# A change to a kernel

A Trainium2 kernel in raw Bass. Each change is traced through the code before it is run; then its result is given, and at the end why.

## The inputs

From the reference program:

~~~python
D_MODEL = 1024
BATCH = 1
SEQ = 256
DEPTH = 1
DEC_BATCH = 1
DEC_SEQ = 64
PAST_LEN = 512
CHUNK = 64
HEAD_DIM = 64
MIX_DIM = D_MODEL
ATT_DIM = MIX_DIM // 2
N_HEADS = ATT_DIM // HEAD_DIM
N_KV_HEADS = max(1, N_HEADS // 4)
Q_PER_KV = N_HEADS // N_KV_HEADS
KV_DIM = N_KV_HEADS * HEAD_DIM
CONV_DIM = MIX_DIM - ATT_DIM
CONV_W = 3
WINDOW = 128
WIN_CHUNKS = WINDOW // CHUNK
IN_DIM = ATT_DIM + 2 * KV_DIM + 3 * CONV_DIM
SPLITS = (ATT_DIM, ATT_DIM + KV_DIM, ATT_DIM + 2 * KV_DIM,
          ATT_DIM + 2 * KV_DIM + CONV_DIM, ATT_DIM + 2 * KV_DIM + 2 * CONV_DIM)
N_EXPERTS = 32
TOP_K = 4
D_FF = D_MODEL
SWIGLU_LIMIT = 7.0
SWIGLU_ALPHA = 1.702
ROW_BLOCK = 128
EPS = 1e-6
NEG = -1e30
kernel_name = 'hybrid_swa_sink_shortconv_moe_stream_step'
_drawn_inputs = setup_inputs
def setup_inputs(seed: int = 0) -> dict:
    key = jax.random.key(seed)
    ks = jax.random.split(key, 19)
    win_cache = min(WINDOW, PAST_LEN)
    def nrm(k, shape, scale=1.0):
        return jax.random.normal(k, shape, jnp.float32) * scale
    return {
        'x_prompt': nrm(ks[0], (BATCH, SEQ, D_MODEL)),
        'x_sample': nrm(ks[1], (DEC_BATCH, DEC_SEQ, D_MODEL)),
        'cache_k': nrm(ks[2], (DEPTH, DEC_BATCH, win_cache, N_KV_HEADS, HEAD_DIM)),
        'cache_v': nrm(ks[3], (DEPTH, DEC_BATCH, win_cache, N_KV_HEADS, HEAD_DIM)),
        'state_conv': nrm(ks[4], (DEPTH, DEC_BATCH, CONV_W - 1, CONV_DIM)),
        'norm1_g': 1.0 + nrm(ks[5], (DEPTH, D_MODEL), 0.1),
        'w_in': nrm(ks[6], (DEPTH, D_MODEL, IN_DIM), D_MODEL ** -0.5),
        'q_norm_g': 1.0 + nrm(ks[7], (DEPTH, HEAD_DIM), 0.1),
        'k_norm_g': 1.0 + nrm(ks[8], (DEPTH, HEAD_DIM), 0.1),
        'sinks': nrm(ks[9], (DEPTH, N_HEADS), 1.0),
        'conv_w': nrm(ks[10], (DEPTH, CONV_W, CONV_DIM), CONV_W ** -0.5),
        'w_out': nrm(ks[11], (DEPTH, MIX_DIM, D_MODEL), MIX_DIM ** -0.5),
        'norm2_g': 1.0 + nrm(ks[12], (DEPTH, D_MODEL), 0.1),
        'w_router': nrm(ks[13], (DEPTH, D_MODEL, N_EXPERTS), D_MODEL ** -0.5),
        'b_router': nrm(ks[14], (DEPTH, N_EXPERTS), 0.01),
        'w_gu': nrm(ks[15], (DEPTH, N_EXPERTS, D_MODEL, 2 * D_FF), D_MODEL ** -0.5),
        'b_gu': nrm(ks[16], (DEPTH, N_EXPERTS, 2 * D_FF), 0.01),
        'w_down': nrm(ks[17], (DEPTH, N_EXPERTS, D_FF, D_MODEL), D_FF ** -0.5),
        'b_down': nrm(ks[18], (DEPTH, N_EXPERTS, D_MODEL), 0.01),
    }
def setup_inputs(seed=0):
    import zlib
    import numpy as np
    out = dict(_drawn_inputs(seed))
    spreads = {}
    factors = {'q_norm_g': 2.719, 'sinks': 8.0, 'b_gu': 8.0, 'b_down': 8.0}
    for name, (base, spread) in spreads.items():
        noise = np.random.default_rng([zlib.crc32(name.encode()), seed]).standard_normal(out[name].shape)
        drawn = base * np.exp(spread * noise) if base else spread * noise
        out[name] = __import__('jax').numpy.asarray(drawn.astype(out[name].dtype))
    for name, factor in factors.items():
        out[name] = (out[name] * factor).astype(out[name].dtype)
    return out
~~~

## The kernel

This version passes the check below. Parts that the changes do not touch are left out, as marked.

~~~python
from contextlib import ExitStack
import concourse.bass as bass
from concourse import mybir
ALU = mybir.AluOpType
ACT = mybir.ActivationFunctionType
AX = mybir.AxisListType
F32 = mybir.dt.float32
F32R = mybir.dt.float32r
I32 = mybir.dt.int32
P = 128
CHUNK = 64
HEAD_DIM = 64
TOP_K = 4
EPS = 1e-6
LIMIT = 7.0
ALPHA = 1.702
CAP = 64
NO_LOGIT = 3.0e38
def hybrid_layer_kernel(nc, x_prompt, x_sample, cache_k, cache_v, state_conv, norm1_g, w_in, q_norm_g,
                        k_norm_g, sinks, conv_w, w_out, norm2_g, w_router, b_router, w_gu, b_gu,
                        w_down, b_down, y_prompt, y_sample, new_k_prompt, new_v_prompt,
                        new_conv_prompt, new_k_sample, new_v_sample, new_conv_sample):
    SEQ, D = x_prompt.shape[1:]
    DEC = x_sample.shape[1]
    IN_DIM = w_in.shape[2]
    NH = sinks.shape[1]
    NKV = cache_k.shape[3]
    KV = NKV * HEAD_DIM
    ATT = NH * HEAD_DIM
    CONV = conv_w.shape[2]
    CW = conv_w.shape[1]
    WIN = cache_k.shape[2]
    NE = w_router.shape[2]
    FF = w_down.shape[2]
    KT = D // P
    FT = FF // P
    CT = CONV // P
    TOK = SEQ + DEC
    NT = 3
    TT = [(0, P), (P, P), (2 * P, DEC)]
    HALF = D // 2
    QT = ATT // P
    NCH = TOK // CHUNK
    SAMPLE = NCH - 1
    MIX = (ATT + CONV) // P
    QKV = ATT + 2 * KV
    PAIRS = NE // 2
    ROUNDS = -(-TOK // CAP)
    FLAT = 2 * FF
    GUC, DNC = KT, FT * D // FLAT
    CH = GUC + DNC
    FPC = FLAT // D
    RAW, SPLIT = 8, 4
# ... lines 54 to 57 left out
    with ctx:
        def sb(name, shape, dt=F32):
            return ctx.enter_context(nc.sbuf_tensor(name, shape, dt))
        class Region:
            def __init__(self, name, size):
                sb(name, [P, size // 4])
                self.base = nc.sbuf_base - size
                self.size, self.name = size, name
                self.at = 0
            def put(self, name, *shape, dt=F32, at=None, rows=P):
                size = 4
                for d in shape:
                    size *= d
                at = self.at if at is None else at
                assert at % 32 == 0 and at + size <= self.size, (self.name, name, at + size)
                self.at = at + -(-size // 32) * 32
                return nc.alloc_sbuf_tensor_at(name, [rows, *shape], dt, offset=self.base + at)
        def sem(name):
            return ctx.enter_context(nc.semaphore(name))
        ps = ctx.enter_context(nc.psum_tensor("ps", [P, 8, 512], F32))
        V_G1, V_CONV, V_QG, V_KG = 0, KT, KT + CW * CT, KT + CW * CT + 1
        V_STATE = V_KG + 1
        NV = V_STATE + (CW - 1) * CT
# ... lines 81 to 107 left out
        work_region = Region("work_region", 46144)
        xhl = work_region.put("xhl", 2, KT, 2 * CAP, dt=F32R)
        he = work_region.put("he", FT, 2 * CAP, dt=F32R)
        ge = work_region.put("ge", FT, CAP, at=work_region.at - FT * 2 * CAP * 4)
        sg = work_region.put("sg", FT, CAP)
        y_hi = work_region.put("y_hi", 2, D, dt=F32R)
        b_dn = work_region.put("b_dn", D, rows=NE)
        y_lo = work_region.put("y_lo", 2, D, dt=F32R, at=work_region.at - D * 4)
        ohT = work_region.put("ohT", 2, NT * P, dt=F32R)
        gu_sb = work_region.put("gu_sb", FLAT)
        ue = work_region.put("ue", FT, CAP)
        oh = work_region.put("oh", NT, 2, 2, CAP)
        w_o = work_region.put("w_o", MIX, D, at=0)
        bias_rows = work_region.put("bias_rows", 2 * FF, rows=NE)
        UW = SEQ + DEC + 2 * (CW - 1)
        uT = work_region.put("uT", CT, UW)
        ident = sb("ident", [P, P])
        ones = sb("ones", [P, P])
        before = sb("before", [P, P])
# ... lines 127 to 158 left out
        gate_row = sb("gate_row", [P, 2])
# ... lines 160 to 190 left out
        oh_ready, oh_turned, ohT_ready = sem("oh_ready"), sem("oh_turned"), sem("ohT_ready")
# ... lines 192 to 194 left out
        gu_copied, folded = sem("gu_copied"), sem("folded")
        g_biased, g_ready, u_biased, u_clipped, sig_ready, gs_ready, h_ready2, hh_ready, he_ready = (
            sem(n) for n in ("g_biased", "g_ready", "u_biased", "u_clipped", "sig_ready", "gs_ready",
                             "hidden_ready", "hh_ready", "he_ready"))
        yh_ready, yl_ready = sem("yh_ready"), sem("yl_ready")
        scattered, added = sem("scattered"), sem("added")
        rows_moved, round_set = sem("rows_moved"), sem("round_set")
        y_ready = sem("y_ready")
        B_VEC = 5
        XT_BANK = [(0, 1), (2, 3), (4,)]
        QK_BANK = [3, 4, 5, 0, 1]
        V_BANK = 2
        SS_BANK = [6, 7]
        BCH_BANK = [3, 4, 5]
        SC = ps[:, 6:8, :].rearrange("p a (b k) -> p (a b) k", b=2)
        PT = ps[:, 0:2, :]
        AO = ps[:, 2, 0:256]
        KO = ps[:, 2, 256:512].rearrange("p (a n) -> p a n", a=2)
        OUT_BANK = [(3, 4), (5, 6), (7, 2)]
        LG = ps[:, 3:3 + NT, 0:NE]
        RK = ps[:, 6, 0:(NT + 1) * NE].rearrange("p (t e) -> p t e", t=NT + 1)
        GU = ps[:, 0:4, :]
        XE = ps[:, 0:2, :].rearrange("p a (k c) -> p (a k) c", c=2 * CAP)
        TU = ps[:, 4:6, :].rearrange("p a (f c) -> p a f c", c=CAP)
        OT = ps[:, 4:6, :]
        Y = ps[:, 6:8, :].rearrange("p a n -> p (a n)")
        gu_dram = w_gu.rearrange("l e (k p) f -> (l e) k p f", p=P)
        dn_dram = w_down.rearrange("l e (m a p) n -> (l e) m p a n", a=FPC, p=P)
        LAST = CH * NE + DNC
        class Chunk:
# ... lines 225 to 244 left out
        AHEAD = [SPLIT - 1, SPLIT]
        EARLY = SPLIT - 1
        def ahead(par, nxt):
            return range(AHEAD[par]) if nxt != NE else range(GUC, GUC + AHEAD[par])
        class LateChunk:
            def __init__(self, n, e, c):
                self.e, self.raw, self.split = e, c % RAW, c % SPLIT
                self.nth = CH * n + c
                self.reload = self.resplit = True
                full = CH * NE // RAW
                self.arrivals = (n - NE) * 2 + full + c // RAW + 1 if self.raw < CH - RAW else n - NE + full + 1
                self.free_raw = self.nth - RAW + 1 if c >= RAW else CH * n
                self.free_split = self.nth - SPLIT + 1
                self.c = c
        def slot(ring, q):
            return ring[:, (q - DNC) % RAW, :]
        in_dram = w_in.rearrange("l (k p) n -> p (l k) n", p=P)
        def key_window(c):
            if c == SAMPLE:
                return 0, WIN + DEC
            first = max(0, c - WIN // CHUNK)
            return (first % 2) * CHUNK, (c + 1 - first) * CHUNK
        def further_rounds(eng, step, each_round=None):
            eng.wait_ge(counts_ready, 2)
            top = eng.value_load(most_i[0:1, 0:1], min_val=0, max_val=TOK)
# ... lines 270 to 283 left out
        def _(sp):
            def load(ch):
                if ch.reload:
                    sp.wait_ge(split_done, ch.free_raw)
                if ch.c < GUC:
                    src, dst = gu_dram[ch.e, ch.c], slot(raw, ch.raw)
                else:
                    src = dn_dram[ch.e, ch.c - GUC]
                    dst = slot(raw, ch.raw).rearrange("p (a n) -> p a n", a=FPC)
                sp.dma_start(dst, src).then_inc(raw_in[ch.raw], 16)
            def step_loads(e, which=range(CH)):
                for c in which:
                    ch = Chunk(e, c)
                    if c >= GUC:
                        ch.e = ch.e - 1
                    load(ch)
# ... lines 300 to 322 left out
            def again(n, e):
                for c in range(CH):
                    load(LateChunk(n, e, c))
# ... lines 326 to 365 left out
        def _(pe):
# ... lines 367 to 380 left out
            def turn_biases():
                pe.wait_ge(bias_in, 16)
                for f in range(2 * FT):
                    last = nc.tensor.transpose(ps[:, 6, f * NE:(f + 1) * NE], bias_rows[:, f * P:(f + 1) * P],
                                               ident[0:NE, 0:NE])
                last.then_inc(bias_turned, 1)
            pe.wait_ge(xnT_ready, len(TT) + 2)
            pe.wait_ge(wqkv_in, 16)
            def sum_squares(i):
                pe.wait_ge(qk_squared, i + 1)
                if i == 0:
                    pe.wait_ge(heads_set, 5)
                if i < 2:
                    pe.wait_ge(bias_ready, 1)
                else:
                    pe.wait_ge(head_std, i - 1)
                mm(ps[:, SS_BANK[i % 2], 0:TOK], head_ones[:, :], qk_sq[:, i, :], start=True, stop=True
                   ).then_inc(head_ss, 1)
# ... lines 399 to 433 left out
            def key_tiles(c):
                off, n = key_window(c)
                parts = [(0, off, min(P, off + n))]
                if off + n > P:
                    parts.append((1, 0, off + n - P))
                return parts
            def turn_probs(c):
                pe.wait_ge(probs_ready, c + 1)
                if c >= 1:
                    pe.wait_ge(probsT_ready, c)
                if c == 0:
                    pe.wait_ge(qk_ready, 1 + QT)
                for b in range(4):
                    for tile, _, k1 in key_tiles(c):
                        last = nc.tensor.transpose(PT[0:k1, tile, b * P:(b + 1) * P],
                                                   probs[:, b, tile * P:tile * P + k1], ident[:, :])
                last.then_inc(probs_turned, 1)
# ... lines 451 to 469 left out
            def turn_keys():
                pe.wait_ge(v_ready, 2)
                nc.tensor.transpose(KO[:, 0, :], kT[:, SEQ - WIN:SEQ], ident[:, :])
                nc.tensor.transpose(KO[0:DEC, 1, :], kT[:, SEQ:TOK], ident[:, :]).then_inc(k_turned, 1)
# ... lines 474 to 510 left out
            def project_out(t, halves=(0, 1)):
                t0, n = TT[t]
                if t == 0:
                    pe.wait_ge(att_mixed, NCH)
                    pe.wait_ge(conv_mixed, CT)
                for half in halves:
                    for j in range(MIX):
                        last = mm(ps[0:n, OUT_BANK[t][half], :], mixT[:, j, t0:t0 + n],
                                  w_o[:, j, half * HALF:(half + 1) * HALF], start=(j == 0), stop=(j == MIX - 1))
                    last.then_inc(out_done, 1)
# ... lines 521 to 547 left out
            def gather(i, tiles=range(KT)):
                if 0 in tiles:
                    pe.wait_ge(oh_ready, i + 1)
                for k in tiles:
                    for t, (_, m) in enumerate(TT):
                        last = mm(XE[:, k, :], hn[0:m, t, k * P:(k + 1) * P], oh[0:m, t, :, 0, :],
                                  start=(t == 0), stop=(t == NT - 1))
                if KT - 1 in tiles:
                    last.then_inc(gathered, 1)
            def gate_up(chunks, s, between=None):
                for k, ch in enumerate(chunks):
                    pe.wait_ge(split_done, ch.nth + 1)
                    for w in (w_hi, w_lo):
                        for n in range(FLAT // 512):
                            last = mm(GU[:, n, :], xhl[:, s, k, :], w[:, ch.split, n * 512:(n + 1) * 512],
                                      start=(k == 0 and w is w_hi), stop=(k == KT - 1 and w is w_lo),
                                      skip_group_check=True)
                    last.then_inc(chunk_used, 1)
                    if between:
                        between(k)
            def down(n, chunks, between=None):
                pe.wait_ge(he_ready, n + 1)
                for m, ch in enumerate(chunks):
                    pe.wait_ge(split_done, ch.nth + 1)
                    for a in range(FPC):
                        for half in range(2):
                            cols = slice(half * HALF, (half + 1) * HALF)
                            w_cols = slice(a * D + half * HALF, a * D + (half + 1) * HALF)
                            for w in (w_hi, w_lo):
                                last = mm(Y[:, cols], he[:, FPC * m + a, :], w[:, ch.split, w_cols],
                                          start=(m == 0 and a == 0 and w is w_hi),
                                          stop=(m == DNC - 1 and a == FPC - 1 and w is w_lo),
                                          skip_group_check=True)
                    last.then_inc(chunk_used, 1)
                    if between:
                        between(m)
            def fold_gu(n, tiles=range(2 * FT)):
                if 0 in tiles:
                    pe.wait_ge(gu_copied, n + 1)
                for f in tiles:
                    last = mm(TU[:, f // FT, f % FT, :], gu_sb[:, f * P:(f + 1) * P], fold[:, :],
                              start=True, stop=True)
                if 2 * FT - 1 in tiles:
                    last.then_inc(folded, 1)
            def turn_oh(i, experts=(0, 1)):
                pe.wait_ge(oh_ready, i + 1)
                for s in experts:
                    for t in range(NT):
                        nc.tensor.transpose(OT[:, s, t * P:(t + 1) * P],
                                            oh[:, t, s, :, :].rearrange("p a c -> p (a c)"), ident[:, :])
                    for t in range(NT):
                        last = mm(OT[:, s, NT * P:NT * P + 1], oh[:, t, s, :, :].rearrange("p a c -> p (a c)"),
                                  gate_col[:, t, s:s + 1], start=(t == 0), stop=(t == NT - 1))
                last.then_inc(oh_turned, 1)
            def scatter(i, u, experts=(0, 1)):
                t, half = u // 2, u % 2
                if u == 0:
                    pe.wait_ge(ohT_ready, i + 1)
                if u >= 2:
                    pe.wait_ge(added, 2 * NT * i + u - 1)
                for s in experts:
                    for y in (y_hi, y_lo):
                        last = mm(ps[:, 6 + half, :], ohT[:, s, t * P:(t + 1) * P],
                                  y[:, s, half * HALF:(half + 1) * HALF],
                                  start=(s == 0 and y is y_hi), stop=(s == experts[-1] and y is y_lo))
                last.then_inc(scattered, 1)
            def chunks_of(e, which):
                return [Chunk(e, c) for c in which]
            def spread_b_down(k):
                u = k - 1
                if u == 0:
                    pe.wait_ge(gatesT_ready, 1)
                    pe.wait_ge(b_down_in, 16)
                if 0 <= u < 2 * NT:
                    t, half = u // 2, u % 2
                    t0, m = t * P, TT[t][1]
                    if u >= 2:
                        pe.wait_ge(b_added, u - 1)
                    mm(ps[0:m, 6 + half, :], gatesT[:, t0:t0 + m], b_dn[:, half * HALF:(half + 1) * HALF],
                       start=True, stop=True).then_inc(b_spread, 1)
            def even(i, e, step):
                def fold_last(k):
                    if k == 0:
                        pe.wait_ge(ohT_ready, i)
                    if k < 4:
                        fold_gu(e - 1, range(4 * k, 4 * k + 4))
                def fold_this(m):
                    if m == 1:
                        pe.wait_ge(u_biased, e)
                        fold_gu(e, range(FT))
                    if m == 2:
                        fold_gu(e, range(FT, 2 * FT))
                first = isinstance(i, int) and i == 0
                if not first:
                    pe.wait_ge(gu_copied, e)
                pe.wait_ge(xl_ready, i + 1)
                gate_up(chunks_of(step, range(GUC)), 0, spread_b_down if first else fold_last)
                if not first:
                    pe.wait_ge(yl_ready, e - 1)
                    down(e - 1, chunks_of(step, range(GUC, CH)), fold_this)
            def odd(i, e, step, last=False):
                def scatter_and_turn(k):
                    if not isinstance(i, int) or i > 0:
                        if k == 1:
                            pe.wait_ge(yl_ready, e - 1)
                        if 1 <= k <= 2 * NT:
                            scatter(i - 1, k - 1)
                    if k == GUC - 1:
                        pe.wait_ge(u_biased, e)
                        turn_oh(i)
                def gather_next(m):
                    if m == 1:
                        pe.wait_ge(gu_copied, e + 1)
                        gather(i + 1, range(KT // 2))
                    if m == 2:
                        gather(i + 1, range(KT // 2, KT))
                pe.wait_ge(gu_copied, e)
                gate_up(chunks_of(step, range(GUC)), 1, scatter_and_turn)
                if not isinstance(i, int) or i > 0:
                    pe.wait_ge(added, 2 * NT * i)
                else:
                    pe.wait_ge(b_added, 2 * NT)
                down(e - 1, chunks_of(step, range(GUC, CH)), None if last else gather_next)
            gather(0)
            pe.wait_ge(rank_ready, 1)
            for t in range(NT):
# ... lines 674 to 680 left out
                odd(i, 2 * i + 1, (i, 1))
            even(PAIRS - 1, NE - 2, NE - 2)
            odd(PAIRS - 1, NE - 1, NE - 1, last=True)
            pe.wait_ge(ohT_ready, PAIRS)
            fold_gu(NE - 1)
            pe.wait_ge(yl_ready, NE - 1)
            down(NE - 1, chunks_of(NE, range(GUC, CH)))
            pe.wait_ge(yl_ready, NE)
            for u in range(2 * NT):
                scatter(PAIRS - 1, u)
            def again(n, e):
                i = n - NE + PAIRS
                pe.wait_ge(added, 2 * NT * i)
                gather(i)
                turn_oh(i, (0,))
                pe.wait_ge(xl_ready, i + 1)
                gate_up([LateChunk(n, e, c) for c in range(GUC)], 0)
                pe.wait_ge(ohT_ready, i + 1)
                fold_gu(n)
                down(n, [LateChunk(n, e, c) for c in range(GUC, CH)])
                pe.wait_ge(yl_ready, n + 1)
                for u in range(2 * NT):
                    scatter(i, u, (0,))
            further_rounds(pe, again)
        @block.scalar
        def _(act):
            A = nc.scalar.activation
            rows = vec_rows
            act.dma_start(rows[V_G1:V_G1 + KT, :], norm1_g.rearrange("l (k p) -> (l k) p", p=P)).then_inc(vec_in, 16)
            act.dma_start(rows[V_CONV:V_CONV + CW * CT, :],
                           conv_w.rearrange("l w (c p) -> (l w c) p", p=P)).then_inc(vec_in, 16)
            for g in range(2):
                half = slice(g * HEAD_DIM, (g + 1) * HEAD_DIM)
                act.dma_start(rows[V_QG:V_QG + 1, half], q_norm_g).then_inc(vec_in, 16)
                act.dma_start(rows[V_KG:V_KG + 1, half], k_norm_g).then_inc(vec_in, 16)
            act.dma_start(rows[V_STATE:NV, :],
                           state_conv.rearrange("l b r (c p) -> (l b r c) p", p=P)).then_inc(vec_in, 16)
# ... lines 718 to 729 left out
            def square_head(i):
                act.wait_ge(qk_done, i + 1)
                A(qk_sq[:, i, :], ps[:, QK_BANK[i], 0:TOK], ACT.Square).then_inc(qk_squared, 1)
            def root_head(i):
                act.wait_ge(head_ss, i + 1)
                A(qk_sq[:, i, :], ps[:, SS_BANK[i % 2], 0:TOK], ACT.Sqrt, bias=eps[:, :], scale=1.0 / HEAD_DIM
                  ).then_inc(head_std, 1)
# ... lines 737 to 747 left out
            def exps(c):
                off, n = key_window(c)
                act.wait_ge(smx_neg, 2 * (c + 1))
                for b in range(4):
                    A(probs[:, b, off:off + n], SC[:, b, off:off + n], ACT.Exp, bias=smx[:, 2, b:b + 1],
                      scale=HEAD_DIM ** -0.5, accum_out=smx[:, 4, b:b + 1]).then_inc(exp_done, 1)
                A(smx[:, 5, :], smx[:, 3, :], ACT.Exp).then_inc(exp_done, 1)
            def copy_probsT(c):
                off, n = key_window(c)
                act.wait_ge(probs_turned, c + 1)
                if c >= 1:
                    act.wait_ge(att_done, c)
                lo = min(P, off + n)
                last = nc.scalar.copy(probsT[0:lo, 0, :], PT[0:lo, 0, :])
                if off + n > P:
                    last = nc.scalar.copy(probsT[0:off + n - P, 1, :], PT[0:off + n - P, 1, :])
                last.then_inc(probsT_ready, 1)
# ... lines 765 to 782 left out
            def rms_h(t):
                _, n = TT[t]
                act.wait_ge(h_ready, 2 * (t + 1))
                if t:
                    act.wait_ge(h_sumsq, t)
                A(junk_h[0:n, :], x[0:n, t, :], ACT.Square, accum_out=st[0:n, 0, t:t + 1]).then_inc(h_sumsq, 1)
                act.wait_ge(h_sumsq, t + 1)
                A(st[0:n, 1, t:t + 1], st[0:n, 0, t:t + 1], ACT.Sqrt, bias=eps[0:n, :], scale=1.0 / D
                  ).then_inc(h_std, 1)
            def split_hi(ch):
                act.wait_ge(raw_in[ch.raw], 16 * ch.arrivals)
                if ch.resplit:
                    act.wait_ge(chunk_used, ch.free_split)
                nc.scalar.copy(w_hi[:, ch.split, :], slot(raw, ch.raw)).then_inc(hi_done, 1)
            def copy_hnT(t):
                _, n = TT[t]
                act.wait_ge(hn_turned, t + 1)
                if t:
                    act.wait_ge(logits_done, t)
                nc.scalar.copy(hnT[:, :, 0:n], ps[:, 0:2, :].rearrange("p a (k t) -> p (a k) t", t=P)[:, :, 0:n]
                               ).then_inc(hnT_ready, 1)
# ... lines 804 to 815 left out
            for t in range(NT):
                A(gates[:, t, :], lg[:, t, :], ACT.Exp, bias=neg_top[:, t:t + 1]).then_inc(gexp_done, 1)
            def split_xh(i, experts=(0, 1)):
                act.wait_ge(gathered, i + 1)
                for s in experts:
                    last = nc.scalar.copy(xhl[:, s, :, 0:CAP], XE[:, :, s * CAP:(s + 1) * CAP])
                last.then_inc(xh_ready, 1)
            def copy_gu(n, last_chunk):
                act.wait_ge(chunk_used, last_chunk.nth + 1)
                nc.scalar.copy(gu_sb[:, :], GU.rearrange("p a n -> p (a n)")).then_inc(gu_copied, 1)
            def sigmoid(n):
                act.wait_ge(g_ready, n + 1)
                A(sg[:, :, :], ge[:, :, :], ACT.Sigmoid, scale=ALPHA).then_inc(sig_ready, 1)
            def split_hh(n):
                act.wait_ge(h_ready2, n + 1)
                nc.scalar.copy(he[:, :, 0:CAP], ue[:, :, :]).then_inc(hh_ready, 1)
            def copy_ohT(i, experts=(0, 1)):
                act.wait_ge(oh_turned, i + 1)
                for s in experts:
                    nc.scalar.copy(ohT[:, s, :], OT[:, s, 0:NT * P])
                nc.scalar.copy(gate_row[:, 0:len(experts)], OT[:, 0:len(experts), NT * P]).then_inc(ohT_ready, 1)
            def split_yh(n, s, last_chunk):
                act.wait_ge(chunk_used, last_chunk.nth + 1)
                A(y_hi[:, s, :], Y, ACT.Copy, scale=gate_row[:, s:s + 1]).then_inc(yh_ready, 1)
            def step(e, at, par, nxt, i=None):
                first = isinstance(e, int) and e == 0
                for c in range(AHEAD[1 - par], CH if not first else GUC):
                    split_hi(Chunk(at, c))
                    if not first and c == (4 if par else 6):
                        sigmoid(e - 1)
                    if not first and c == (5 if par else 7):
                        split_hh(e - 1)
                    if c == 9 or (first and c == GUC - 1):
                        copy_gu(e, Chunk(at, GUC - 1))
                        if par:
                            copy_ohT(i)
                for c in ahead(par, nxt):
                    split_hi(Chunk(nxt, c))
                    if par and c == 1:
                        split_xh(i + 1)
                if not first:
                    split_yh(e - 1, 1 - par, Chunk(at, CH - 1))
                else:
                    act.wait_ge(gates_turned, 1)
# ... lines 860 to 867 left out
                step(2 * i, (i, 0), 0, (i, 1))
                step(2 * i + 1, (i, 1), 1, (i + 1, 0), i=i)
            step(NE - 2, NE - 2, 0, NE - 1)
            step(NE - 1, NE - 1, 1, NE, i=PAIRS - 1)
            sigmoid(NE - 1)
            split_hh(NE - 1)
            split_yh(NE - 1, 1, Chunk(NE, CH - 1))
            def again(n, e):
                i = n - NE + PAIRS
                act.wait_ge(scattered, 2 * NT * i)
                split_xh(i, (0,))
                copy_ohT(i, (0,))
                for c in range(CH):
                    if c == GUC:
                        copy_gu(n, LateChunk(n, e, GUC - 1))
                        sigmoid(n)
                        split_hh(n)
                    split_hi(LateChunk(n, e, c))
                split_yh(n, 0, LateChunk(n, e, CH - 1))
            further_rounds(act, again)
        @block.vector
        def _(dve):
            V = nc.vector
# ... lines 891 to 945 left out
            def softmax(c):
                off, n = key_window(c)
                S = 4 * c
# ... lines 949 to 955 left out
                dve.wait_ge(smx_step, S + 2)
                V.tensor_scalar(smx[:, 2, :], smx[:, 1, :], -1.0, None, ALU.mult).then_inc(smx_neg, 1)
                V.tensor_tensor(smx[:, 3, :], sink[:, :], smx[:, 1, :], ALU.subtract).then_inc(smx_neg, 1)
                dve.wait_ge(exp_done, 5 * (c + 1))
                V.tensor_tensor(smx[:, 6, :], smx[:, 4, :], smx[:, 5, :], ALU.add).then_inc(smx_step, 1)
                dve.wait_ge(smx_step, S + 3)
                V.reciprocal(smx[:, 7, :], smx[:, 6, :]).then_inc(smx_step, 1)
# ... lines 963 to 965 left out
            def convolve(j):
# ... lines 967 to 979 left out
                W = UW - (CW - 1)
# ... lines 981 to 986 left out
                V.scalar_tensor_tensor(out=cv[:, :], in0=uT[:, j, 2:2 + W], scalar=tap(2), in1=cv[:, :],
                                       op0=ALU.mult, op1=ALU.add).then_inc(rows_moved, 1)
            def gate_conv(j):
                dve.wait_ge(bch_done, 3 * j + 3)
                dve.wait_ge(rows_moved, j + 1)
                B = ps[:, BCH_BANK[2], 0:TOK]
                V.tensor_tensor(mixT[:, QT + j, 0:SEQ], B[:, 0:SEQ], cv[:, 0:SEQ], ALU.mult)
                V.tensor_tensor(mixT[:, QT + j, SEQ:TOK], B[:, SEQ:TOK], cv[:, SEQ + CW - 1:], ALU.mult
                                ).then_inc(conv_mixed, 1)
# ... lines 996 to 1007 left out
            def norm_h(t):
                _, n = TT[t]
                for half in range(2):
                    cols = slice(half * HALF, (half + 1) * HALF)
                    dve.wait_ge(out_done, 2 * t + half + 1)
                    V.tensor_tensor(x[0:n, t, cols], ps[0:n, OUT_BANK[t][half], :], x[0:n, t, cols], ALU.add
                                    ).then_inc(h_ready, 1)
                dve.wait_ge(h_std, t + 1)
                V.reciprocal(st[0:n, 2, t:t + 1], st[0:n, 1, t:t + 1]).then_inc(h_rstd, 1)
                dve.wait_ge(h_rstd, t + 1)
                V.scalar_tensor_tensor(out=hn[0:n, t, :], in0=x[0:n, t, :], scalar=st[0:n, 2, t:t + 1],
                                       in1=g2[0:n, :], op0=ALU.mult, op1=ALU.mult).then_inc(hn_ready, 1)
            n_route = [0]
            def then(ins):
                n_route[0] += 1
                ins.then_inc(route, 1)
                dve.wait_ge(route, n_route[0])
            def choose(t):
# ... lines 1026 to 1029 left out
                then(V.tensor_copy(top4[:, t, 0:TOP_K], top8[:, t, 0:TOP_K]))
                V.tensor_scalar(neg_top[:, t:t + 1], top8[:, t, 0:1], -1.0, None, ALU.mult).then_inc(top_ready, 1)
                then(V.match_replace(left[:, t, :], top4[:, t, :], lg[:, t, :], -NO_LOGIT))
                then(V.tensor_tensor(sel[:, t, :], left[:, t, :], lg[:, t, :], ALU.not_equal))
                if n < P:
                    then(V.memset(sel[n:P, t, :], 0.0))
                V.tensor_tensor(sel_sum[:, t + 1, :], sel_sum[:, t, :], sel[:, t, :], ALU.add).then_inc(sel_ready, 1)
                dve.wait_ge(sel_ready, t + 1)
            def split_lo(ch):
                dve.wait_ge(hi_done, ch.nth + 1)
                V.tensor_tensor(w_lo[:, ch.split, :], slot(raw, ch.raw), w_hi[:, ch.split, :], ALU.subtract
                                ).then_inc(split_done, 1)
            def mark_rows(i, e, experts=(0, 1)):
                for s in experts:
                    V.tensor_tensor(oh[:, :, s, :, :], row_ids[:, :].unsqueeze(1).unsqueeze(1).to_broadcast([P, NT, 2, CAP]),
                                    rank[:, :, bass.ds(e + s, 1)].unsqueeze(3).to_broadcast([P, NT, 2, CAP]),
                                    ALU.is_equal)
                V.tensor_copy(gate_col[:, :, 0:len(experts)], gates[:, :, bass.ds(e, len(experts))]).then_inc(oh_ready, 1)
            dve.wait_ge(router_set, 2)
            dve.wait_ge(router_in, 48)
# ... lines 1050 to 1074 left out
            V.memset(smx[:, 0, 0:1], 0.0).then_inc(rank_ready, 1)
            def split_xl(i, experts=(0, 1)):
                dve.wait_ge(xh_ready, i + 1)
                for s in experts:
                    last = V.tensor_tensor(xhl[:, s, :, CAP:], XE[:, :, s * CAP:(s + 1) * CAP], xhl[:, s, :, 0:CAP],
                                           ALU.subtract)
                last.then_inc(xl_ready, 1)
            def gate_and_up(n, e):
                bias = lambda f0: b_guT[:, f0:f0 + FT, bass.ds(e, 1)].to_broadcast([P, FT, CAP])
                dve.wait_ge(folded, n + 1)
                V.tensor_tensor(ge[:, :, :], TU[:, 0], bias(0), ALU.add).then_inc(g_biased, 1)
                V.tensor_tensor(ue[:, :, :], TU[:, 1], bias(FT), ALU.add).then_inc(u_biased, 1)
                dve.wait_ge(g_biased, n + 1)
                V.tensor_scalar(ge[:, :, :], ge[:, :, :], LIMIT, None, ALU.min).then_inc(g_ready, 1)
                dve.wait_ge(u_biased, n + 1)
                V.tensor_scalar(ue[:, :, :], ue[:, :, :], LIMIT, -LIMIT, ALU.min, ALU.max).then_inc(u_clipped, 1)
            def hidden(n):
                dve.wait_ge(sig_ready, n + 1)
                V.tensor_tensor(ge[:, :, :], ge[:, :, :], sg[:, :, :], ALU.mult).then_inc(gs_ready, 1)
                dve.wait_ge(u_clipped, n + 1)
                dve.wait_ge(gs_ready, n + 1)
                V.scalar_tensor_tensor(out=ue[:, :, :], in0=ue[:, :, :], scalar=1.0, in1=ge[:, :, :],
                                       op0=ALU.add, op1=ALU.mult).then_inc(h_ready2, 1)
            def split_hl(n):
                dve.wait_ge(hh_ready, n + 1)
                V.tensor_tensor(he[:, :, CAP:], ue[:, :, :], he[:, :, 0:CAP], ALU.subtract).then_inc(he_ready, 1)
            def split_yl(n, s):
                dve.wait_ge(yh_ready, n + 1)
                V.scalar_tensor_tensor(out=y_lo[:, s, :], in0=Y, scalar=gate_row[:, s:s + 1], in1=y_hi[:, s, :],
                                       op0=ALU.mult, op1=ALU.subtract).then_inc(yl_ready, 1)
            def add_rows(done, told, base, units=range(2 * NT)):
                for u in units:
                    t, half = u // 2, u % 2
                    _, m = TT[t]
                    cols = slice(half * HALF, (half + 1) * HALF)
                    dve.wait_ge(done, base + u + 1)
                    V.tensor_tensor(x[0:m, t, cols], ps[0:m, 6 + half, :], x[0:m, t, cols], ALU.add
                                    ).then_inc(told, 1)
            def step(e, at, par, nxt, i=None, last=False):
                first = isinstance(e, int) and e == 0
                adds = par and not (isinstance(e, int) and e == 1)
                for c in range(AHEAD[1 - par], CH if not first else GUC):
                    split_lo(Chunk(at, c))
                    if adds and c - 3 in range(2 * NT):
                        add_rows(scattered, added, 2 * NT * (i - 1), [c - 3])
                    if not first and c == (3 if par else 5):
                        gate_and_up(e - 1, e - 1)
                    if not first and c == (4 if par else 6):
                        hidden(e - 1)
                    if not first and c == (5 if par else 7):
                        split_hl(e - 1)
                    if par and not last and c == 9:
                        dve.wait_ge(oh_turned, i + 1)
                        mark_rows(i + 1, 2 * i + 2)
                    if first:
                        add_rows(b_spread, b_added, 0, [c - SPLIT])
                if first:
                    add_rows(b_spread, b_added, 0, range(GUC - SPLIT, 2 * NT))
                for c in ahead(par, nxt):
                    split_lo(Chunk(nxt, c))
                    if par and c == 1:
                        split_xl(i + 1)
                if not first:
                    split_yl(e - 1, 1 - par)
            split_lo(Chunk(0, EARLY))
            split_xl(0)
# ... lines 1141 to 1144 left out
                step(2 * i + 1, (i, 1), 1, (i + 1, 0), i=i)
            step(NE - 2, NE - 2, 0, NE - 1)
            step(NE - 1, NE - 1, 1, NE, i=PAIRS - 1, last=True)
            gate_and_up(NE - 1, NE - 1)
            hidden(NE - 1)
            split_hl(NE - 1)
            split_yl(NE - 1, 1)
            add_rows(scattered, added, 2 * NT * (PAIRS - 1))
            def next_round(q):
                V.tensor_scalar(row_ids[:, :], row_ids[:, :], float(CAP), None, ALU.add).then_inc(round_set, 1)
                dve.wait_ge(round_set, q)
                V.memset(smx[:, 0, 2:3], 0.0)
            def again(n, e):
                i = n - NE + PAIRS
                dve.wait_ge(added, 2 * NT * i)
                mark_rows(i, e, (0,))
                split_xl(i, (0,))
                for c in range(CH):
                    if c == GUC:
                        gate_and_up(n, e)
                        hidden(n)
                        split_hl(n)
                    split_lo(LateChunk(n, e, c))
                split_yl(n, 0)
                add_rows(scattered, added, 2 * NT * i)
            further_rounds(dve, again, next_round)
            V.memset(smx[:, 0, 1:2], 0.0).then_inc(y_ready, 1)
_INS = ['x_prompt', 'x_sample', 'cache_k', 'cache_v', 'state_conv', 'norm1_g', 'w_in', 'q_norm_g', 'k_norm_g',
        'sinks', 'conv_w', 'w_out', 'norm2_g', 'w_router', 'b_router', 'w_gu', 'b_gu', 'w_down', 'b_down']
_OUTS = [(1, 256, 1024), (1, 64, 1024), (1, 1, 128, 2, 64), (1, 1, 128, 2, 64), (1, 1, 2, 512),
         (1, 1, 128, 2, 64), (1, 1, 128, 2, 64), (1, 1, 2, 512)]
def kernel(**inputs):
# ... lines 1177 to 1182 left out
    for name in _INS:
        a = _np.ascontiguousarray(inputs[name])
        arrays[f"in_{name}_dram"] = a
        args.append(nc.dram_tensor(f"in_{name}_dram", a.shape, _mybir.dt.from_np(a.dtype), kind="ExternalInput").ap())
    for i, shape in enumerate(_OUTS):
        dt = _mybir.dt.from_np(_np.dtype("float32"))
        args.append(nc.dram_tensor(f"out_{i}_dram", shape, dt, kind="ExternalOutput").ap())
# ... lines 1190 to 1193 left out
~~~

## The check

Each version is built for the chip and then run in the instruction-level simulator with its race detector on. The run must end, and the outputs must be finite and agree with the reference within bounds. A version can fail by a data race, a semaphore race, a deadlock, NaN or inf, wrong values, a read of memory that it has not written, or a refusal by the build. The simulator fills memory that was never written with NaN and refuses most reads of bytes that still belong to an earlier tile.

## Change 1, to the kernel above

~~~diff
--- before.py
+++ after.py
@@ -218,6 +218,8 @@
         TU = ps[:, 4:6, :].rearrange("p a (f c) -> p a f c", c=CAP)
         OT = ps[:, 4:6, :]
         Y = ps[:, 6:8, :].rearrange("p a n -> p (a n)")
+        LAST_BANK = [2, 3, 4, 5, 6, 7]
+        Y_LAST = ps[:, 0:2, :].rearrange("p a n -> p (a n)")
         gu_dram = w_gu.rearrange("l e (k p) f -> (l e) k p f", p=P)
         dn_dram = w_down.rearrange("l e (m a p) n -> (l e) m p a n", a=FPC, p=P)
         LAST = CH * NE + DNC
@@ -565,7 +567,7 @@
                     last.then_inc(chunk_used, 1)
                     if between:
                         between(k)
-            def down(n, chunks, between=None):
+            def down(n, chunks, between=None, out=Y):
                 pe.wait_ge(he_ready, n + 1)
                 for m, ch in enumerate(chunks):
                     pe.wait_ge(split_done, ch.nth + 1)
@@ -574,7 +576,7 @@
                             cols = slice(half * HALF, (half + 1) * HALF)
                             w_cols = slice(a * D + half * HALF, a * D + (half + 1) * HALF)
                             for w in (w_hi, w_lo):
-                                last = mm(Y[:, cols], he[:, FPC * m + a, :], w[:, ch.split, w_cols],
+                                last = mm(out[:, cols], he[:, FPC * m + a, :], w[:, ch.split, w_cols],
                                           start=(m == 0 and a == 0 and w is w_hi),
                                           stop=(m == DNC - 1 and a == FPC - 1 and w is w_lo),
                                           skip_group_check=True)
@@ -599,18 +601,21 @@
                         last = mm(OT[:, s, NT * P:NT * P + 1], oh[:, t, s, :, :].rearrange("p a c -> p (a c)"),
                                   gate_col[:, t, s:s + 1], start=(t == 0), stop=(t == NT - 1))
                 last.then_inc(oh_turned, 1)
-            def scatter(i, u, experts=(0, 1)):
+            def scatter(i, u, experts=(0, 1), last_pair=False):
                 t, half = u // 2, u % 2
                 if u == 0:
                     pe.wait_ge(ohT_ready, i + 1)
-                if u >= 2:
+                if u >= 2 and not last_pair:
                     pe.wait_ge(added, 2 * NT * i + u - 1)
                 for s in experts:
                     for y in (y_hi, y_lo):
-                        last = mm(ps[:, 6 + half, :], ohT[:, s, t * P:(t + 1) * P],
-                                  y[:, s, half * HALF:(half + 1) * HALF],
-                                  start=(s == 0 and y is y_hi), stop=(s == experts[-1] and y is y_lo))
-                last.then_inc(scattered, 1)
+                        last = mm(ps[:, LAST_BANK[u] if last_pair else 6 + half, :],
+                                  ohT[:, s, t * P:(t + 1) * P], y[:, s, half * HALF:(half + 1) * HALF],
+                                  start=(s == 0 and y is y_hi),
+                                  stop=(s == (1 if last_pair else experts[-1]) and y is y_lo),
+                                  skip_group_check=last_pair)
+                if not last_pair or 1 in experts:
+                    last.then_inc(scattered, 1)
             def chunks_of(e, which):
                 return [Chunk(e, c) for c in which]
             def spread_b_down(k):
@@ -656,6 +661,12 @@
                         pe.wait_ge(u_biased, e)
                         turn_oh(i)
                 def gather_next(m):
+                    if last:
+                        if m == 1:
+                            pe.wait_ge(gu_copied, e + 1)
+                            pe.wait_ge(ohT_ready, i + 1)
+                            fold_gu(e)
+                        return
                     if m == 1:
                         pe.wait_ge(gu_copied, e + 1)
                         gather(i + 1, range(KT // 2))
@@ -667,7 +678,7 @@
                     pe.wait_ge(added, 2 * NT * i)
                 else:
                     pe.wait_ge(b_added, 2 * NT)
-                down(e - 1, chunks_of(step, range(GUC, CH)), None if last else gather_next)
+                down(e - 1, chunks_of(step, range(GUC, CH)), gather_next)
             gather(0)
             pe.wait_ge(rank_ready, 1)
             for t in range(NT):
@@ -681,13 +692,14 @@
                 odd(i, 2 * i + 1, (i, 1))
             even(PAIRS - 1, NE - 2, NE - 2)
             odd(PAIRS - 1, NE - 1, NE - 1, last=True)
-            pe.wait_ge(ohT_ready, PAIRS)
-            fold_gu(NE - 1)
+            down(NE - 1, chunks_of(NE, range(GUC, CH)), out=Y_LAST)
             pe.wait_ge(yl_ready, NE - 1)
-            down(NE - 1, chunks_of(NE, range(GUC, CH)))
+            pe.wait_ge(u_biased, NE)
+            for u in range(2 * NT):
+                scatter(PAIRS - 1, u, (0,), last_pair=True)
             pe.wait_ge(yl_ready, NE)
             for u in range(2 * NT):
-                scatter(PAIRS - 1, u)
+                scatter(PAIRS - 1, u, (1,), last_pair=True)
             def again(n, e):
                 i = n - NE + PAIRS
                 pe.wait_ge(added, 2 * NT * i)
@@ -834,10 +846,10 @@
                 for s in experts:
                     nc.scalar.copy(ohT[:, s, :], OT[:, s, 0:NT * P])
                 nc.scalar.copy(gate_row[:, 0:len(experts)], OT[:, 0:len(experts), NT * P]).then_inc(ohT_ready, 1)
-            def split_yh(n, s, last_chunk):
+            def split_yh(n, s, last_chunk, rows=Y):
                 act.wait_ge(chunk_used, last_chunk.nth + 1)
-                A(y_hi[:, s, :], Y, ACT.Copy, scale=gate_row[:, s:s + 1]).then_inc(yh_ready, 1)
-            def step(e, at, par, nxt, i=None):
+                A(y_hi[:, s, :], rows, ACT.Copy, scale=gate_row[:, s:s + 1]).then_inc(yh_ready, 1)
+            def step(e, at, par, nxt, i=None, last=False):
                 first = isinstance(e, int) and e == 0
                 for c in range(AHEAD[1 - par], CH if not first else GUC):
                     split_hi(Chunk(at, c))
@@ -853,6 +865,10 @@
                     split_hi(Chunk(nxt, c))
                     if par and c == 1:
                         split_xh(i + 1)
+                    if last and c == GUC:
+                        sigmoid(e)
+                    if last and c == GUC + 1:
+                        split_hh(e)
                 if not first:
                     split_yh(e - 1, 1 - par, Chunk(at, CH - 1))
                 else:
@@ -868,10 +884,8 @@
                 step(2 * i, (i, 0), 0, (i, 1))
                 step(2 * i + 1, (i, 1), 1, (i + 1, 0), i=i)
             step(NE - 2, NE - 2, 0, NE - 1)
-            step(NE - 1, NE - 1, 1, NE, i=PAIRS - 1)
-            sigmoid(NE - 1)
-            split_hh(NE - 1)
-            split_yh(NE - 1, 1, Chunk(NE, CH - 1))
+            step(NE - 1, NE - 1, 1, NE, i=PAIRS - 1, last=True)
+            split_yh(NE - 1, 1, Chunk(NE, CH - 1), Y_LAST)
             def again(n, e):
                 i = n - NE + PAIRS
                 act.wait_ge(scattered, 2 * NT * i)
@@ -1098,17 +1112,17 @@
             def split_hl(n):
                 dve.wait_ge(hh_ready, n + 1)
                 V.tensor_tensor(he[:, :, CAP:], ue[:, :, :], he[:, :, 0:CAP], ALU.subtract).then_inc(he_ready, 1)
-            def split_yl(n, s):
+            def split_yl(n, s, rows=Y):
                 dve.wait_ge(yh_ready, n + 1)
-                V.scalar_tensor_tensor(out=y_lo[:, s, :], in0=Y, scalar=gate_row[:, s:s + 1], in1=y_hi[:, s, :],
+                V.scalar_tensor_tensor(out=y_lo[:, s, :], in0=rows, scalar=gate_row[:, s:s + 1], in1=y_hi[:, s, :],
                                        op0=ALU.mult, op1=ALU.subtract).then_inc(yl_ready, 1)
-            def add_rows(done, told, base, units=range(2 * NT)):
+            def add_rows(done, told, base, units=range(2 * NT), banks=(6, 7) * NT):
                 for u in units:
                     t, half = u // 2, u % 2
                     _, m = TT[t]
                     cols = slice(half * HALF, (half + 1) * HALF)
                     dve.wait_ge(done, base + u + 1)
-                    V.tensor_tensor(x[0:m, t, cols], ps[0:m, 6 + half, :], x[0:m, t, cols], ALU.add
+                    V.tensor_tensor(x[0:m, t, cols], ps[0:m, banks[u], :], x[0:m, t, cols], ALU.add
                                     ).then_inc(told, 1)
             def step(e, at, par, nxt, i=None, last=False):
                 first = isinstance(e, int) and e == 0
@@ -1134,6 +1148,12 @@
                     split_lo(Chunk(nxt, c))
                     if par and c == 1:
                         split_xl(i + 1)
+                    if last and c == GUC:
+                        gate_and_up(e, e)
+                    if last and c == GUC + 1:
+                        hidden(e)
+                    if last and c == GUC + 2:
+                        split_hl(e)
                 if not first:
                     split_yl(e - 1, 1 - par)
             split_lo(Chunk(0, EARLY))
@@ -1145,11 +1165,8 @@
                 step(2 * i + 1, (i, 1), 1, (i + 1, 0), i=i)
             step(NE - 2, NE - 2, 0, NE - 1)
             step(NE - 1, NE - 1, 1, NE, i=PAIRS - 1, last=True)
-            gate_and_up(NE - 1, NE - 1)
-            hidden(NE - 1)
-            split_hl(NE - 1)
-            split_yl(NE - 1, 1)
-            add_rows(scattered, added, 2 * NT * (PAIRS - 1))
+            split_yl(NE - 1, 1, Y_LAST)
+            add_rows(scattered, added, 2 * NT * (PAIRS - 1), banks=LAST_BANK)
             def next_round(q):
                 V.tensor_scalar(row_ids[:, :], row_ids[:, :], float(CAP), None, ALU.add).then_inc(round_set, 1)
                 dve.wait_ge(round_set, q)
~~~

### Trace

1. Hunks, in order.
- New names: `LAST_BANK` is banks 2..7, and `Y_LAST` is banks 0 and 1.
- `down` takes `out`.
- `scatter` takes `last_pair`: banks from `LAST_BANK`, no `added` wait, and `scattered` raised only in the pass with expert 1.
- `gather_next` in the last odd step waits on `gu_copied` and `ohT_ready` and runs `fold_gu(31)` after m=1.
- The PE tail runs `down(31)` into banks 0,1 and then scatters in two passes.
- ACT: `split_yh` takes `rows`. `sigmoid(31)` and `split_hh(31)` move after `split_hi(Chunk(NE,8))` and `split_hi(Chunk(NE,9))`.
- DVE: `gate_and_up`, `hidden` and `split_hl` of 31 move after `split_lo` of NE chunks 8, 9 and 10. `split_yl` and `add_rows` take banks.

2. Constants. D=FF=1024, so KT=FT=8, FLAT=2048, GUC=8, DNC=4, CH=12, FPC=2, NE=32, PAIRS=16. `AHEAD=[3,4]`, so `ahead(1, NE)` is `range(8, 12)` and the new `c == GUC`, `GUC + 1` and `GUC + 2` branches are all met.

3. Chunk numbers. The body of `Chunk` is left out. The counts fix the order, though: step 0 uses 8 chunks and each later step 12, so step 31 holds nth 368..379 and its down chunks are 376..379. The four NE chunks are then 380..383. The ring has four split slots, so NE chunk 8 replaces 376 (m=0 of `down(30)`), chunk 9 replaces 377 (m=1), 10 replaces 378 and 11 replaces 379. By the formula visible in `LateChunk`, the waits are `chunk_used` at 377, 378, 379 and 380.

4. Does the PE fold deadlock? After m=1 it waits `gu_copied` 32 and `ohT_ready` 16. ACT gives both at c==9 of its loop over step 31, needing `chunk_used` 376 (all gate chunks) and `oh_turned` 16. `turn_oh(15)` ran at k=7 of `gate_up`. Nothing there needs the fold, so both are met.

5. PSUM for the fold: TU is banks 4,5. The earlier OT contents are read by `copy_ohT`, closed by `pe.wait_ge(ohT_ready, i + 1)`. TU of expert 30 was read before `u_biased` 31, waited for ahead of `turn_oh`. `down(30)` accumulates in banks 6,7, so the fold's starts do not clear its bits.

6. SBUF for the early `gate_and_up(31)`: does writing `ge` hit something `down(30)` still reads? `he` is 8 tiles of 128 words, 512 bytes each, 4096 in all. `ge` is put at `work_region.at - FT * 2 * CAP * 4`, the start of `he`, and is 2048 bytes: `he` tiles 0..3. `down` reads `he[:, FPC * m + a, :]`, so m=0,1 read tiles 0..3. DVE waits `folded` 32, raised by a matmul issued after those of m=1. The Trainium skill's TensorE page says MATMULs start and complete in program order. That write is therefore ordered.

7. Next, `split_hh(31)`: `nc.scalar.copy(he[:, :, 0:CAP], ue[:, :, :])` writes all eight tiles. Tiles 4,5 are stationary operands of m=2 and tiles 6,7 of m=3 of `down(30)`. What orders it after them? ACT order is `split_hi(380)` (m=0 used), `sigmoid(31)`, `split_hi(381)` (`chunk_used` 378, so m=0 and m=1 used), then `split_hh` with `act.wait_ge(h_ready2, 32)`.

8. The other side of that wait is DVE: `split_lo(380)`, `gate_and_up(31)` on `folded` 32, `split_lo(381)` on `hi_done`, and `hidden(31)` on `sig_ready`, `u_clipped` and `gs_ready`. The latest PE event in this chain is the fold after m=1. No count reaches 379 or 380. The first ACT wait that covers m=2 is in `split_hi` of NE chunk 10, which follows `split_hh` in ACT's order. Raw arrivals rest on SP waits for `split_done`, which say nothing of m=2 either.

9. Could the placement be rescued by how other steps do it? In an odd step, `split_hh(e-1)` comes at c=5, after `split_hi` of c=3, whose slot was m=3 of the preceding `down`. The removed tail ran `split_hh(31)` after all four NE splits, the last waiting `chunk_used` 380. The moved call has lost exactly that wait. The write to tiles 4..7 and the reads by m=2,3 are unordered.

10. `split_hl(31)` writes `he[:, :, CAP:]` after `split_lo` of NE chunk 10, which implies only 379 (m=2 done). Tiles 6,7 against m=3 are unordered too.

11. Banks of the tail. `down(31)` in banks 0,1 follows `gu_copied` 32, and no gather intervenes. `scatter` in banks 2,3 follows the same copy; banks 4,5 follow `u_biased` 32; banks 6,7 follow `yl_ready` 31. DVE and ACT read `Y_LAST` in banks 0,1, apart from the scatter banks.

12. Accumulation: the first pass starts at s=0, `y_hi`; the second has no start and adds where the written bits are set. Each unit has its own bank, so no start clears another's bits. `scattered` rises six times, 91..96, matching `add_rows` with base 90, and `added` ends at 96 as `again` expects.

13. `ue` and `sg` reuse: `ue` of expert 30 was read by ACT before `hh_ready` 31, which `split_hl(30)` waited for. `sg` was read before `gs_ready` 31, awaited in `hidden(30)`, ahead of the new work. Both close.

14. Weighing: no deadlock or build refusal shows in the printed lines. One hazard stands on every schedule as missing order: ACT's write of `he` tiles 4..7 against PE's reads in m=2 and m=3 of `down(30)`. If the overlap happens, values of expert 30 would also be wrong, but the race detector should report first. The remaining doubt is the unseen `Chunk`, whose `free_split` might wait for more than the ring needs. The forecast is a data race on `he`.

Verdict before the run: it fails with a data race (chance of passing: 8 in 100).

### Result

The version failed with a data race.

~~~text
RaceCondition: Single-core race (core 0)
WRITE(sg_76) without proper synchronization with prior op READ(he_74) which is PE instruction #4888, but this WRITE is only synchronized with PE instructions through #4884.
Prior Instruction I-2003 :  PE Matmult out=[dt.float32@ps_set+3584:[[4096, 128], [1, 512]]] in=[dt.float32r@w_lo_54_set+4608:[[8192, 128], [1, 512]], dt.float32r@he_74_set+512:[[1024, 128], [1, 128]]] start_tensor_calc=False stop_tensor_calc=False tile_size=(128, 128) tile_position=(0, 0) 
Current Instruction I-2853 : ACT Activation wait:S[g_ready]>=32 out=[dt.float32@sg_76_set:[[512, 128], [1, 512]]] in=[dt.float32@ge_75_set:[[512, 128], [1, 512]], 0, 1.702, 0] func=ActivationFunctionType.Sigmoid  update:S[sig_ready]++1
~~~

## Trying a fix

The message names ACT's `sigmoid(31)` writing `sg`, synchronized with PE only through #4884, against PE read #4888 of `he` at +512 words. `ge` is put at the start of `he` and takes 2048 bytes; `sg` follows directly, so it is `he` tiles 4 to 7. Word 512 is tile 4, read by m=2 of `down(30)` into bank 7. `g_ready` 32 leads back through `folded` 32 only to the fold after m=1. Moving `sigmoid(e)` to `c == GUC` set this off; the trace checked `ge` and `split_hh`, but not `sg`. Steps 7 to 10 rightly find the same slip in the `he` writes. One repair is to have `chunk_used` 380 before `sigmoid(31)`. `split_yh(30)` waits for exactly `Chunk(at, CH - 1).nth + 1`, in printed code; behind it, `sigmoid`, `split_hh` and, through `hh_ready`, `split_hl` are all covered.

~~~diff
--- before.py
+++ after.py
@@ -866,10 +866,9 @@
                     if par and c == 1:
                         split_xh(i + 1)
-                    if last and c == GUC:
-                        sigmoid(e)
-                    if last and c == GUC + 1:
-                        split_hh(e)
                 if not first:
                     split_yh(e - 1, 1 - par, Chunk(at, CH - 1))
+                    if last:
+                        sigmoid(e)
+                        split_hh(e)
                 else:
                     act.wait_ge(gates_turned, 1)
~~~

The wait for 380 puts all of `down(30)` before the writes of `sg` and `he`. DVE now stands in `hidden(31)` while ACT runs its last two `split_hi` calls and `split_yh(30)`; these need PE's m=2 and m=3, whose chunks DVE has already split, so no cycle appears. Semaphore counts are unchanged. The remaining risk is a second fault in the two-pass scatter or in the left-out lines; the printed waits cover its banks. Chance of passing: 88 in 100.

The patched version passed the check.

The run reports no race in the checked program, and the moved calls do not deadlock in it; the patched version was not run on a chip. The patch cures the fault. It gives up the overlap of expert 31's sigmoid, `hidden` and `he` splits with m=2 and m=3 of `down(30)`. The fold and `gate_and_up` stay early. Right after `split_hi` of NE chunk 11 would likely also do, resting on the left-out `Chunk`.

## Why change 1 failed

`Region.put` sets the cursor to the end of whatever it placed, also after an explicit `at=`. When that end lies inside an older buffer, a buffer placed next shares the older buffer's bytes, and a write to it must be ordered after the last earlier read of the shared bytes. The kernel before the change called `sigmoid(31)` after `split_yh(30)`, whose own wait covers m=3. The overlap comes from the code, the missing order from the message. The Trainium skill's architecture page says engines run independently unless a semaphore orders them, so a chip could corrupt expert 30's result; not run.

The trace in hindsight. The forecast was right, but by a later write than the reported one. Steps 6 to 8 decided it: tiles 4,5 are read in m=2, while the chain reaches only the fold after m=1.

Step 13 is false where it says "Both close": for `sg` it weighs only the reuse of its own values, not the bytes shared with `he`. Step 14's "One hazard" is false too: the `sg` write, `split_hh` and `split_hl` are all unordered.

The `split_hh` and `split_hl` races follow from the code if the left-out `Chunk` waits only for the last use of its own slot; the run stopped at an earlier write and did not show them. The patched version orders both. Step 3 rested on the left-out `Chunk`; slot 2 in the message agrees with 378 % 4. The message also shows that the wait ACT makes before it splits chunk 380 does not reach m=2, which answers the doubt about a stronger `free_split` for the reported write.

To carry over. When a write is moved earlier, work out each buffer's bytes from the allocator's cursor, including buffers placed just after an explicit `at=`, and require that the write is ordered after the last earlier read of those same bytes, whichever buffer's name that read uses. In SBUF, reads of the other bytes of a shared buffer need no such order: the early `gate_and_up(31)` writes only tiles 0 to 3 and is safe after m=1.
